# A change to a kernel

A Trainium2 kernel in raw Bass. Each change is traced through the code before it is run; then its result is given, and at the end why.

## The inputs

From the reference program:

~~~python
D_MODEL = 1024
BATCH = 1
SEQ = 512
DEPTH = 1
CHUNK = 64
N_META = 16
PAD = CHUNK - N_META
A_KDIM = 128
A_HEADS = D_MODEL // A_KDIM
A_FDIM = A_HEADS * A_KDIM
A_WIDTH = D_MODEL // 2
A_VDIM = A_WIDTH // A_HEADS
POOL_WINDOWS = (2, 4, 8, 16)
B_GROUPS = 4
B_WIDTH = D_MODEL // 2
B_GDIM = B_WIDTH // B_GROUPS
N_BRANCH = 2
SPLITS = (A_FDIM, 2 * A_FDIM, 2 * A_FDIM + A_WIDTH, 2 * A_FDIM + 2 * A_WIDTH,
          2 * A_FDIM + 2 * A_WIDTH + B_WIDTH, 2 * A_FDIM + 2 * A_WIDTH + B_WIDTH + D_MODEL)
IN_COLS = 2 * A_FDIM + 2 * A_WIDTH + B_WIDTH + N_BRANCH * D_MODEL
D_FF = ((8 * D_MODEL // 3 + 127) // 128) * 128
CONV_W = 3
EPS = 1e-6
DEPTH_2 = 2
HEAD_DIM = 64
N_Q_HEADS = 12
N_KV_HEADS_A = 4
N_MEM_HEADS = 4
N_MEM = 256
MIX_WIDTH = (N_Q_HEADS + N_MEM_HEADS) * HEAD_DIM
W_IN_A = (N_Q_HEADS + 2 * N_KV_HEADS_A + N_MEM_HEADS) * HEAD_DIM
W_IN_B = (3 * N_Q_HEADS + N_MEM_HEADS) * HEAD_DIM
WINDOW = 128
BLOCK = 128
GRID_W = 64
NA_ROWS_MAX = 8
NA_COLS = 16
def setup_inputs(seed=0):
    out = dict(first_inputs(seed))
    for name, value in second_inputs(seed + 1).items():
        if name != "x":
            out[name + "_2"] = value
    return out
def setup_inputs(seed=0):
    import zlib
    import numpy as np
    out = dict(_drawn_inputs(seed))
    spreads = {}
    factors = {'b_f': 8.0,
     'head_norm_g': 2.733,
     'conv_b': 8.0,
     'norm_mix_2': 6.479,
     'norm_ffn_2': 2.726,
     'norm_mem_2': 8.0,
     'norm_final_2': 2.875,
     'sink_a_2': 4.831}
    for name, (base, spread) in spreads.items():
        noise = np.random.default_rng([zlib.crc32(name.encode()), seed]).standard_normal(out[name].shape)
        drawn = base * np.exp(spread * noise) if base else spread * noise
        out[name] = __import__('jax').numpy.asarray(drawn.astype(out[name].dtype))
    for name, factor in factors.items():
        out[name] = (out[name] * factor).astype(out[name].dtype)
    return out
~~~

## The kernel

This version passes the check below. Parts that the changes do not touch are left out, as marked.

~~~python
from contextlib import ExitStack
import concourse.bass as bass
from concourse import mybir
from concourse.alu_op_type import AluOpType as ALU
ACT = mybir.ActivationFunctionType
AX = mybir.AxisListType
F32 = mybir.dt.float32
F32R = mybir.dt.float32r
U8 = mybir.dt.uint8
P = 128
D = 1024
KD = D // P
# ... lines 13 to 30 left out
HD = 64
VS = HD + 1
QH = 12
KVA = 4
MH = 4
AH = QH + MH
# ... lines 37 to 43 left out
def columns():
    at, n = {}, 0
    for name, width in (("lb0", 8), ("lb1", 8), ("norm1", 8), ("b_f", 8), ("head_g", 4), ("pool_scale", 4),
                        ("norm2", 8), ("conv_w", 3 * FT), ("conv_b", FT), ("final_g", 8), ("mix_g", 16),
                        ("ffn_g", 16), ("mem_g", 8), ("out_g", 8), ("sink", QH)):
        at[name] = n
# ... lines 50 to 52 left out
def constant_columns():
    at, n = {}, 0
    for name, width in (("ident", P), ("ones", P), ("eps", 1), ("slopes", QH), ("pair_ones", P), ("restart", T1),
                        ("first_counts", 64)):
        at[name] = n
# ... lines 58 to 60 left out
def build(nc, t):
    pc, cc = columns(), constant_columns()
    ctx = ExitStack()
    with ctx:
# ... lines 65 to 67 left out
        def sb(at, name, shape, dt=F32):
            size = 1 if dt == U8 else 4
            for n in shape[1:]:
                size *= n
            x = nc.alloc_sbuf_tensor_at(name, shape, dt, offset=at[0])
            at[0] += (size + 31) // 32 * 32
            return x
# ... lines 75 to 83 left out
        minus = sb(fixed, "minus", [P, 4])
# ... lines 85 to 93 left out
        at = [region]
# ... lines 95 to 102 left out
        at = [first_rows]
# ... lines 104 to 107 left out
        meta_rows = sb(at, "meta_rows", [META, D])
        meta_square = sb(at, "meta_square", [META, D])
        assert at[0] <= scratch
        x_square, x_product = sb([scratch], "x_square", [P, D]), sb([scratch + 4 * D], "x_product", [P, D])
        at = [scratch]
        sq = [sb(at, f"sq{i}", [P, T1]) for i in range(2)]
        acc = sb(at, "acc", [P, T1])
        rstd = sb(at, "rstd", [P, T1])
        sig = sb(at, "sig", [P, T1])
        row_scale = rstd
        mask_rows = nc.alloc_sbuf_tensor_at("mask_rows", [P, LEVELS * P + CONV - SEQ], F32, offset=at[0])
        pool_a = sb(at, "pool_a", [P, PADC + T1])
        pool_b = sb(at, "pool_b", [P, PADC + T1])
        at = [scratch + 5 * 4 * T1]
        zt = [sb(at, f"zt{i}", [P, T1]) for i in range(2)]
        ta = sb(at, "ta", [P, T1])
        tb = sb(at, "tb", [P, T1])
        at = [region + 2 * HEADS * 4 * T1]
        mix_hi = sb(at, "mix_hi", [P, KD, T1], F32R)
        mix_lo = sb(at, "mix_lo", [P, KD, T1], F32R)
        at = [region]
        g_hi = sb(at, "g_hi", [P, FH, T1], F32R)
        g_lo = sb(at, "g_lo", [P, FH, T1], F32R)
        ub = sb(at, "ub", [P, 4 + SEQ])
        cv = [sb(at, f"cv{i}", [P, T1]) for i in range(3)]
        si = sb(at, "si", [P, T1])
        gv = sb(at, "gv", [P, T1])
        ffn_end = at[0]
        mem_rows = sb(at, "mem_rows", [P, 2, D])
        mem_square = sb(at, "mem_square", [P, D])
        mem_stat = sb(at, "mem_stat", [P, 3, 2])
        k_lo_unused = region + 4 * SEQ * (AH + QH + KVA)
        at = [k_lo_unused]
        mk_raw = sb(at, "mk_raw", [P, 2 * MH, NMEM])
        spare_bias = at[0]
        mz_hi = sb(at, "mz_hi", [P, KD, NMEM], F32R)
        mz_lo = sb(at, "mz_lo", [P, KD, NMEM], F32R)
        ur, vr = cv[0], cv[1]
        memory_end = at[0]
        assert at[0] <= scratch
        out_rows = sb([ffn_end], "out_rows", [P, CHUNKS, D])
        at = [scratch + 5 * 4 * T1]
        mk_hi = sb(at, "mk_hi", [P, MH, NMEM], F32R)
# ... lines 151 to 157 stand in the diff
        rsum = [sb(at, f"rsum{i}", [P, 4]) for i in range(3)]
        rpb_last = sb(at, "rpb_raw2", [P, NMEM])
        at = [region]
        q_pair = sb(at, "q_pair", [P, AH, SEQ], F32R)
        y_heads = sb([region], "y_heads", [P, AH, SEQ])
        k_hi = sb(at, "k_hi", [P, QH, SEQ], F32R)
        k_lo = sb(at, "k_lo", [P, QH, SEQ], F32R)
        v_tok = sb(at, "v_tok", [P, 4, QH * VS])
        assert at[0] <= scratch
        scaled_heads = [sb([scratch + i * 4 * 2 * T1], f"scaled_heads{i}", [P, 2, SEQ]) for i in range(2)]
        att_scale = sig
        first_bias = sb([scratch], "bias0", [P, 3 * NMEM])
        ls_first = sb([scratch + 2 * 4 * T1], "ls0", [P, 4, 3 * P])
        assert 4 * 4 * 3 * P <= 3 * 4 * T1
        ls_second = [sb([tails[b]], f"ls1_{b}", [P, 3 * P]) for b in range(4)]
        rpb_raw = [sb([w_at[i] + 4 * UNIT], f"rpb_raw{i}", [P, NMEM]) for i in range(2)] + [rpb_last]
        assert at[0] <= scratch
        at = [fixed[0] - 2 * 4 * KD * T1]
        ls_third = sb(at, "ls2", [P, 4, 3 * P])
        last_bias = sb(at, "bias2", [P, 3 * NMEM])
        bias = [(first_bias, sb([(spare_bias, early_con)[l]], f"bias1_{l}", [P, 3 * NMEM]), last_bias)
                for l in range(2)]
        pts = [[sb(at, f"pts{i}_{b}", [P, blocks * P]) for b, blocks in enumerate((2, 3, 3, 2))] for i in range(2)]
        assert at[0] <= fixed[0]
        pin_hi, pin_lo = ([sb([region + slot * 4 * T1], f"pin_{kind}{g}", [P, T1], F32R) for g, slot in enumerate(slots)]
                          for kind, slots in (("hi", (3, 1, 11, 6)), ("lo", (7, 2, 5, 15))))
        at = [scratch]
        lf = sb(at, "lf", [P, T1])
        kk = sb(at, "kk", [P, T1])
        A = sb(at, "A", [P, T1])
        qe = sb(at, "qe", [P, SEQ])
        kd = sb(at, "kd", [P, 2 * META + 3 * P])
        X = [sb(at, f"X{i}", [P, SEQ]) for i in range(3)]
        kdt = sb(at, "kdt", [P, 4, P])
        og_sigma = [sb([at[0] - 4 * SEQ + i * 4 * T1], f"og_sigma{i}", [P, T1]) for i in range(2)]
        sc = sb(at, "sc", [P, SEQ])
        sc0 = sb(at, "sc0", [META, CONV - SEQ])
        st = sb(at, "st", [P, 4, VD])
        dec = sb(at, "dec", [P, 4])
        vh = sb(at, "vh", [P, CHUNKS, VD])
        vh0 = sb(at, "vh0", [META, VD])
        spare = sb(at, "spare", [P, 1])
# ... lines 200 to 205 stand in the diff
            return ps[i][:, :, 0:CONV // 2]
        def late(x):
            return x[:, QLO:T1]
        def two(x):
            return x.rearrange("p (b n) -> p b n", b=2)
        masks = all_masks[:, 0:LEVELS * P].rearrange("p (g l b) -> p g l b", g=2, l=LEVELS)
        meta_mask = all_masks[0:META, LEVELS * P + 2:]
        ident = con[:, cc["ident"]:cc["ident"] + P]
        ones = con[:, cc["ones"]:cc["ones"] + P]
        pair_ones = con[:, cc["pair_ones"]:cc["pair_ones"] + P]
        restart = con[:, cc["restart"]:cc["restart"] + T1]
        eps = con[:, cc["eps"]:cc["eps"] + 1]
        def vec(name, i=0):
            return par[:, bass.ds(pc[name] + i, 1)]
        def halves(x, l):
            h = 2 ** l
            v = x[:, META:T1].rearrange("p (n s h) -> p n s h", s=2, h=h)
            return v[:, :, 0, :], v[:, :, 1, :], v[:, :, 0, h - 1:h].to_broadcast([P, SEQ // (2 * h), h])
        def first_left(x, l):
            h = 2 ** l
            v = x[:, META:KEYS].rearrange("p (n s h) -> p n s h", s=2, h=h)
            return v[:, :, 0, :], v[:, :, 0, h - 1:h].to_broadcast([P, P // h, h])
        def last_left(x, l):
            h = 2 ** l
            v = x[:, KEYS:T1].rearrange("p (c n s h) -> p c n s h", c=2, s=2, h=h)
            return v[:, :, ::-1, 0, ::-1], v[:, :, ::-1, 0, h - 1:h].to_broadcast([P, 2, P // (2 * h), h])
        def keys_of(x, l):
            v = x[:, 0:2 * P].rearrange("p (n s h) -> p n s h", s=2, h=2 ** l)
            return v[:, :, 0, :], x[:, 0:2 * P].rearrange("p (c n s h) -> p c n s h", c=2, s=2, h=2 ** l)[:, :, :, 1, :]
        def queries_of(x, l):
            return x[:, 2 * P:].rearrange("p (n h) -> p n h", h=2 ** l)
        exchange = kdt[:, 0, :]
        def o_block(h, c):
            lo = (2 * (h % 2) + c // 2) * P
            return ps[3][c % 2 * VD:(c % 2 + 1) * VD, 0, lo:lo + P]
        def last_keys():
            return chunked(kk[:, KEYS:], 2)[:, :, ::-1]
        def chunked(x, n):
            return x.rearrange("p (c t) -> p c t", c=n)
        x_loaded = [sem(f"x_loaded{c}") for c in range(CHUNKS)]
        ident_loaded, meta_loaded, par_loaded = sem("ident_loaded"), sem("meta_loaded"), sem("par_loaded")
        const_loaded, late_loaded = sem("const_loaded"), sem("late")
        w_loaded = [sem("w_loaded0"), sem("w_loaded1")]
# ... lines 249 to 270 left out
            def at(self, name, count):
                return self.sems[name], count + self.base[name]
# ... lines 273 to 296 left out
        att_counts = {"mk_hi": 1, "mk_lo": 1, "scaled": 10, "q_hi": 10, "q_lo": 10, "va": 1, "vd": 1, "v23": 1, "s": 4 * AH, "ls": 4 * AH, "neg": AH, "exp": 4 * AH, "t": 4 * AH,
                      "pa": 3 * AH, "pd": AH, "y": AH, "sum": QH, "inv": AH, "out": AH, "bias": QH,
# ... lines 299 to 319 left out
            UNITS[name] = len(WIDTHS)
            WIDTHS += [width] * count
        FREED, so_far = {}, (0, 0)
        for name, a, b in ([("qf", 8, 8), ("v", 0, 1), ("pinog", 4, 4), ("gates", 8, 8),
                            ("out", 4, 4)] + [(f"{w}_{h}", c, c) for h in "ab" for w, c in (("up", FH), ("down", 4))]
                           + [x for l in range(2) for x in
                              [(f"qk{l}", (5, 7)[l], (5, 7)[l]), (f"out{l}", 4, 4)]
                              + [(f"{w}{l}_{h}", c, c) for h in "ab" for w, c in (("up", FH), ("down", 4))]]):
            FREED[name] = so_far
            so_far = (so_far[0] + a, so_far[1] + b)
        POOL_HEADS, NORM_HEADS = (0, 1, 2, 4), (3, 5, 7)
        O_READS = 5
        def x_of(h, l):
            return X[(LEVELS * h + l) % 3]
        def psv(tokens, i):
            return out516(i) if tokens == CONV else ps[i][:, 0, 0:tokens]
        def shaped(tokens, x):
            return two(x[:, 0:CONV]) if tokens == CONV else x[:, 0:tokens]
        def z_tile(x, k, tokens):
            return late(x[:, k, :]) if tokens == CONV else x[:, k, 0:tokens]
        def natural(x):
            return x.rearrange("p (r b c) -> p b r c", r=GRID_R, c=HB)
        def blocked(x):
            return x.rearrange("p (b r c) -> p b r c", r=GRID_R, c=HB)
        TURNED = ((slice(0, 7 * HD), slice(HD, SEQ)), (slice(7 * HD, SEQ), slice(0, HD)))
        def turned_blocks(x):
            return ((blocked(x)[:, 1:], slice(0, 7)), (blocked(x)[:, 0:1], slice(7, 8)))
        def banks(i):
            return (ps[1][:, 1, :], ps[2][:, 0, :], ps[2][:, 1, :])[i % 3]
        def z_bank(k):
            i, b = ((2, 0), (2, 1), (3, 0), (3, 1), (1, 0), (1, 1), (2, 0), (2, 1))[k]
            return ps[i][:, b, :]
        COPIES = {"act": (0, 1, 4, 5, 2, 3), "dve": (6, 7)}
        def x_copies(k):
            who = "act" if k in COPIES["act"] else "dve"
            return x_copied[who], COPIES[who].index(k) + 1
        def first_scale(column, rows=P):
            return stat[0:rows, 5, column:column + 1]
        def turned_memory(k):
            return ps[2 + k % 4 // 2][:, k % 2, k // 4 * NMEM:(k // 4 + 1) * NMEM]
        def ls(r, b):
            return (ls_first[:, b, :], ls_second[b][:, :], ls_third[:, b, :])[r]
        def memory_bank(m, c=0):
            i, b = (2, m % 4) if m % 4 < 2 else ((3, 1)[m // 4], c)
            return ps[i][:, b, 0:NMEM]
        def y_slot(head):
            return chunked(y_heads[:, head // 2 * 2, :], 4)[:, :, head % 2 * HD:(head % 2 + 1) * HD]
        def y_bank(r):
            return (ps[1][:, 0, :], ps[0][:, 1, :], ps[0][:, 0, :])[r][:, 0:4 * VS]
        def values_of(x, h0, heads):
            return x[:, h0 * VS:(h0 + heads) * VS].rearrange("p (h d) -> p h d", h=heads)[:, :, 0:HD]
        def by_head(x):
            return x.rearrange("p (h d) -> p h d", d=HD)
        def v_bank(l, half, c):
            if l == 0 or half:
                return ps[(0, 3)[c // 2]][:, c % 2, :]
            return ((ps[2], 0), (ps[2], 1), (ps[1], 1), (ps[1], 0))[c][0][:, (0, 1, 1, 0)[c], :]
        def turn_bank(k):
            i, b = ((1, 1), (2, 0), (2, 1), (0, 1), (3, 0), (3, 1), (1, 1), (2, 0))[k]
            return ps[i][:, b, :]
        HALF_SEQ, DONE = SEQ // 2, (KD - 1) * P
        def last_bank(m, half=0):
            i, b = (2, 1) if half else (2 + m % 4 // 2, m % 2)
            return ps[i][:, b, :]
        def last_z(m):
            return (ur, vr)[m % 2]
        def last_scale(c):
            return stat[:, 5, c:c + 1]
        def span(memory, b, l):
            return (0, NMEM) if memory or l else ((P, 2 * P), (0, 3 * P), (0, 3 * P), (0, 2 * P))[b]
        def key_block(memory, b, j, l):
            if memory:
                return j
            return (b + j) % 4 if l else max(b - 1, 0) + j
        def head_steps(eng, step, first=0, steps=AH + 3):
            for h in range(first, steps):
                step(h, h % 3, h, h // 3)
        def pieces(tokens):
            return (6, CONV // 6) if tokens == CONV else (4, P)
        def conv_outs(s):
            if s == 0:
                return [(ps[0][:, b, 0:CONV // 2], T1 - CONV + b * CONV // 2, CONV // 2) for b in range(2)]
            return [(ps[1][:, 0, 0:SEQ], META, SEQ)]
        def token_scale(l, c):
            return stat[:, (12, 5)[l], c:c + 1]
        def h_tile(tokens, k):
            return late(H[:, k, :]) if tokens == CONV else H[:, k, META:]
        def peeled(eng, count, body, this, after):
            if this == after:
                with eng.Fori(0, count) as i:
                    body(i, this)
            else:
                with eng.Fori(0, count - 1) as i:
                    body(i, this)
                body(count - 1, after)
        def after(name, count):
            n = UNITS[name] + count
            return WIDTHS[n] if n < len(WIDTHS) else None
        block = ctx.enter_context(nc.Block())
        def cols(w, c0, kt=KD, k0=0, width=P):
            return w[k0 * P:(k0 + kt) * P, bass.ds(c0, width)].rearrange("(k p) c -> p k c", p=P)
        def turn_of(level):
            return level + 1 if level <= 3 else level + 3
        @block.sync
        def _(sp):
            sp.dma_start(con[:, 0:P], t["constants"][:, 0:P]).then_inc(ident_loaded, 16)
# ... lines 426 to 496 left out
            for l in range(2):
                w = (t["w_in_a_2"], t["w_in_b_2"])[l][0]
                qkw = (QH + (KVA, QH)[l]) * HD
                vw = (KVA, QH)[l] * HD
# ... lines 501 to 515 left out
                if l == 1:
                    with sp.Fori(0, QH // 3 - 1) as g:
# ... lines 518 to 529 left out
        def _(pool):
# ... lines 531 to 600 left out
            for x, heads in ((v_tok, QH), (mv, MH)):
                for c in range(4):
                    pool.memset(x[:, c, :].rearrange("p (h d) -> p h d", h=heads)[:, :, HD:VS], 1.0)\
                        .then_inc(ones_set, 1)
            for l in range(2):
# ... lines 606 to 628 left out
                for h in range(2, QH):
# ... lines 630 to 639 left out
        def _(act):
# ... lines 641 to 732 left out
            def log_keys(h):
# ... lines 734 to 736 left out
                act.activation(chunked(B[:, KEYS:], 2), last_keys(), ACT.Ln, bias=tiny[:, :]).then_inc(mx["log_k"], 1)
# ... lines 738 to 781 left out
            def head(h):
# ... lines 783 to 805 left out
                act.activation(kdt[:, 1:, :], chunked(ps[2][:, 1, P:], 3), ACT.Copy).then_inc(mx["kdt"], 1)
# ... lines 807 to 820 left out
            def taken(p):
                act.wait_ge(mx["o"], 2 * p + 3)
                for g in range(2):
                    for odd in range(2):
                        act.activation(chunked(qf[g * VD:(g + 1) * VD, 4 * p, META:], CHUNKS)[:, odd::2, :],
                                       chunked(ps[3][odd * VD:(odd + 1) * VD, 0, g * 2 * P:(g + 1) * 2 * P], 2),
# ... lines 827 to 1018 left out
            def layer(l):
# ... lines 1020 to 1068 left out
                def exps(h, r, memory, blocks):
                    for b in blocks:
                        lo, width = span(memory, b, l)
                        act.activation(ls(r, b)[:, lo:lo + width], ls(r, b)[:, lo:lo + width], ACT.Exp,
                                       bias=neg_max[r][:, b:b + 1])\
                           .then_inc(s["exp"], 1)
                def copy(h, memory, b):
                    _, width = span(memory, b, l)
                    act.wait_ge(*s.at("t", 4 * h + (b + 1)))
                    act.wait_ge(*s.at("y", h - 1))
                    act.activation(pts[h % 2][b][:, 0:width], ps[3][:, b % 2, 0:width], ACT.Copy).then_inc(s["pa"], 1)
# ... lines 1080 to 1082 left out
                def step(h, r, n_, g):
                    mid, back = 1 <= n_ <= AH, 2 <= n_ < AH + 2
                    memory = n_ - 1 >= QH
                    if back:
                        copy(h - 2, n_ - 2 >= QH, 0)
                    if n_ == AH + 1:
                        turned_hi(0)
                    if mid:
                        act.wait_ge(*s.at("neg", h))
                        if l == 0 and not memory:
                            act.activation(sink_exp[(h - 1) % 4][:, :], neg_max[(r + 2) % 3][:, :], ACT.Exp,
                                           bias=vec("sink", h - 1))
                        exps(h - 1, (r + 2) % 3, memory, (0,))
                    for b in (1, 2):
                        if back:
                            copy(h - 2, n_ - 2 >= QH, b)
                        if n_ == AH + 1:
                            turned_hi(b)
                        if mid:
                            exps(h - 1, (r + 2) % 3, memory, ((1,), (2, 3))[b - 1])
# ... lines 1103 to 1125 left out
        def _(dve):
# ... lines 1127 to 1131 left out
            dve.memset(minus[:, :], -1.0)
# ... lines 1133 to 1243 left out
            def keys(h):
# ... lines 1245 to 1249 left out
                dve.tensor_scalar(last_keys(), chunked(qf[:, 2 * h + 1, KEYS:], 2), lbc[:, 2, h:h + 1],
# ... lines 1251 to 1297 left out
            def key_decays():
                last_two = A[:, META - 2:META].rearrange("p (g o) -> p g o", o=1)[:, ::-1]
                dve.tensor_tensor(chunked(kd[:, 0:2 * META], 2), last_two.to_broadcast([P, 2, META]),
                                  chunked(B[:, 0:META], 1).to_broadcast([P, 2, META]), ALU.add).then_inc(mx["kd_sub"], 1)
                ends = chunked(A[:, META:KEYS], 2)[:, :, P - 1:P].to_broadcast([P, 2, P])
                dve.tensor_tensor(chunked(kd[:, 2 * META:META + KEYS], 2), ends, chunked(B[:, META:KEYS], 2), ALU.add)
# ... lines 1304 to 1330 left out
            def head(h):
# ... lines 1332 to 1363 left out
                for g in range(2):
                    pair = slice(g * 2 * P, (g + 1) * 2 * P)
                    x = dve.tensor_tensor(chunked(sc[:, pair], 2), chunked(ps[2][:, 0, pair], 2),
# ... lines 1367 to 1564 left out
                    dve.tensor_tensor(tile, tile, ps[1][:, half, 0:HALF_SEQ], ALU.add).then_inc(last["add"], 1)
# ... lines 1566 to 1657 left out
            def layer(l):
# ... lines 1659 to 1697 left out
                    if l == 0 and m < KD:
                        final_scaled(m)
                    if m == 4:
                        dve.wait_ge(*s.at("mk_hi", 1))
                        dve.tensor_tensor(mk_lo[:, :, :], mk_raw[:, MH * l:MH * l + MH, :], mk_hi[:, :, :].bitcast(F32),
                                          ALU.subtract).then_inc(s["mk_lo"], 1)
                if l == 0:
                    rest_heads(2 * pairs - 1)
                n = UNITS[f"v{l}"]
                def values_taken(half, count, width):
                    if half == (0, 1)[l]:
                        dve.wait_ge(*s.at("v23", 1))
                    else:
                        dve.wait_ge(used, n + count * (half + 1) + 2)
                    for c in range(2, 4):
                        x = dve.tensor_scalar(values_of(v_tok[:, c, :], half * width // HD, width // HD),
                                              by_head(v_bank(l, half, c)[:, 0:width]), token_scale(l, c), 1.0,
                                              ALU.mult, ALU.mult)
                    x.then_inc(s["vd"], 1)
                if l == 0:
                    dve.wait_ge(att_loaded, 16)
                def scored(h, b):
                    dve.wait_ge(*s.at("s", 4 * h + (b + 1)))
                def biased(h, r, b):
                    lo, width = span(False, b, l)
                    at_ = (0, NMEM, NMEM, 2 * NMEM)[b] if l else lo
                    dve.tensor_tensor_reduce(ls(r, b)[:, lo:lo + width], banks(r + b)[:, 0:width],
                                             bias[l][r][:, at_:at_ + width], 1.0, 3 * NEG, ALU.add, ALU.max,
                                             row_max[r][:, b:b + 1]).then_inc(s["ls"], 1)
                def largest(h, r, b):
                    def pairs_of(x):
                        return x.rearrange("p (j k) -> p j k", j=2)
                    dve.tensor_tensor_reduce(pairs_of(ls(r, b)[:, 0:NMEM]), pairs_of(banks(r + b)[:, 0:NMEM]),
                                             ones.rearrange("p (o k) -> p o k", o=1).to_broadcast([P, 2, P]),
                                             1.0, 3 * NEG, ALU.mult, ALU.max, row_max[r][:, b:b + 1])\
                       .then_inc(s["ls"], 1)
                def copy(h, memory, b):
                    _, width = span(memory, b, l)
                    dve.wait_ge(*s.at("t", 4 * h + (b + 1)))
                    dve.wait_ge(*s.at("y", h - 1))
                    dve.tensor_copy(pts[h % 2][b][:, 0:width], ps[3][:, 1, 0:width]).then_inc(s["pd"], 1)
                def negated(h, r):
                    if l == 0:
# ... lines 1741 to 1748 stand in the diff
                    for b in blocks:
                        scored(h, b)
                        biased(h, h, b)
                    if 3 in blocks:
                        dve.wait_ge(*s.at("ls", 4 * h + 4))
                        negated(h, h)
                def turned_lo(k):
                    dve.wait_ge(*s.at("hi", k + 1))
                    dve.tensor_tensor(mix_lo[:, k, 0:SEQ], turn_bank(k), mix_hi[:, k, 0:SEQ].bitcast(F32),
                                      ALU.subtract).then_inc(s["lo"], 1)
                def step(h, r, n_, g):
                    banded, front, back, done = n_ < QH, n_ < AH, 2 <= n_ < AH + 2, n_ >= 4
                    back_memory = n_ - 2 >= QH
                    rb = (r + 1) % 3
                    summed = biased if banded else largest
                    if front:
                        dve.wait_ge(*s.at("t", 4 * h - 8))
                        if banded:
                            dve.wait_ge(*s.at("bias", h + 1))
                        scored(h, 0)
                    if front:
                        summed(h, r, 0)
                        scored(h, 1)
                        summed(h, r, 1)
                    if done:
                        y = chunked(y_bank((r + 2) % 3), 4)
                        sums, total = y[:, :, HD:VS], row_sum[h % 2][:, :].rearrange("p (c o) -> p c o", o=1)
                        factor = rsum[h % 3][:, :].rearrange("p (c o) -> p c o", o=1)
                        dve.wait_ge(*s.at("y", h - 3))
                        if l == 0 and n_ - 4 < QH:
                            dve.tensor_tensor(total, sums, sink_exp[h % 4][:, :].rearrange("p (c o) -> p c o", o=1), ALU.add)\
                               .then_inc(s["sum"], 1)
                            dve.wait_ge(*s.at("sum", h - 3))
                            dve.reciprocal(factor, total).then_inc(s["inv"], 1)
                        else:
                            dve.reciprocal(factor, sums).then_inc(s["inv"], 1)
                        dve.wait_ge(*s.at("inv", h - 3))
                        dve.tensor_tensor(y_slot(h - 4), y[:, :, 0:HD], factor.to_broadcast([P, 4, HD]), ALU.mult)\
                           .then_inc(s["out"], 1)
                    if front:
                        scored(h, 2)
                        dve.memset(carrier[:, :], 0.0)
                        summed(h, r, 2)
                        scored(h, 3)
                    if n_ == AH + 1:
                        turned_lo(0)
                    if back:
                        copy(h - 2, back_memory, 3)
                    if n_ == AH + 1:
                        turned_lo(1)
                        turned_lo(2)
                    if front:
                        summed(h, r, 3)
                        dve.wait_ge(*s.at("ls", 4 * h + 4))
# ... lines 1803 to 1810 stand in the diff
                    for i in range(count):
                        m = count * half + i
                        first = 8 * i // count
                        blocks = range(first % 4, first % 4 + 8 // count)
                        if final and i == count - 1:
                            front_blocks(1, blocks[:len(blocks) // 2])
                            values_taken(half, count, width)
                            front_blocks(1, blocks[len(blocks) // 2:])
                        elif final:
                            front_blocks(first // 4, blocks)
                        elif i == count - 1:
                            values_taken(half, count, width)
                        if not final or i < count - 1:
                            split_lo(n + m + 2, i % 2, WIDTHS[n + m + 2])
                        if l and m == 0:
                            rest_heads(2 * pairs - 1)
                head_steps(dve, step, 2, AH + 4)
                for k in range(3, KD):
                    turned_lo(k)
                split_lo(UNITS[f"out{l}"] + 1, 1)
                residual(f"out{l}", SEQ, norm_f[l], lambda k: vec("ffn_g", KD * l + k), order_in=l)
                if l == 0:
                    ffn("0", SEQ, ffn2[0], norm_a1, norm_f0, g=lambda k: vec("mix_g", KD + k), order_out=1)
                else:
                    ffn("1", SEQ, ffn2[1], None, norm_f1)
            layer(0)
            layer(1)
        @block.tensor
        def _(pe):
            uses = [0, 0]
            def column_halves(out, weights, moving, start, stop):
                for t in range(2):
                    x = pe.matmul(out[t * VD:(t + 1) * VD], weights[:, t * VD:(t + 1) * VD], moving, start=start, stop=stop)
                return x
            def products(s, k, w0, rhs_hi, rhs_lo, outs, first, last):
                rounded(s, k, w0, rhs_hi, rhs_lo, outs, first)
                return rest(s, k, w0, rhs_hi, outs, last)
            def rounded(s, k, w0, rhs_hi, rhs_lo, outs, first):
                for rhs, a in ((rhs_hi, first), (rhs_lo, False)):
                    for out, lo, width in outs:
                        pe.matmul(out, w_hi[s][:, w0 + k * P:w0 + (k + 1) * P], rhs[:, lo:lo + width],
                                  start=a, stop=False)
            def rest(s, k, w0, rhs_hi, outs, last):
                for out, lo, width in outs:
# ... lines 1855 to 2228 left out
            def merged_gemm(tile_ready):
# ... lines 2230 to 2258 left out
                def values(u, m):
                    s = (n + u) % 2
                    pe.wait_ge(lo_done, n + u + 3)
                    if m == 6:
                        pe.wait_ge(ps_free[1], freed[1] + 5)
                    for kk_ in range(4):
                        k = 4 * (m % 2) + kk_
                        for zz, ww, a, b in ((mz_hi, w_hi, k == 0, False), (mz_lo, w_hi, False, False),
                                             (mz_hi, w_lo, False, k == KD - 1)):
                            for c in range(2):
                                x = pe.matmul(memory_bank(m, c), zz[:, k, c * P:(c + 1) * P],
                                              ww[s][:, kk_ * NMEM:(kk_ + 1) * NMEM], start=a, stop=b)
                        if (m, kk_) == (6, 1):
                            pe.wait_ge(*norm_a0.at("acc", 2 * KD + 2))
                            for i, sums in enumerate((acc, sig)):
                                for c in range(4):
                                    y = pe.matmul(ps[2][:, 0, 4 * i + c:4 * i + c + 1], sums[:, c * P:(c + 1) * P],
                                                  ones[:, 0:1], start=True, stop=True)
                            y.then_inc(norm_a0["sum"], 1)
                        elif (m, kk_) == (7, 2):
                            norm_spread(norm_a0, SEQ)
                    return x
                for u, (kind, m) in enumerate(MERGED):
# ... lines 2282 to 2285 left out
                    else:
                        x = values(u, m)
# ... lines 2288 to 2296 left out
            def layer(l):
# ... lines 2298 to 2310 left out
                def scores(h, r, n_, b, kv):
                    memory = n_ >= QH
                    _, width = span(memory, b, l)
                    bank = banks(r + b)[:, 0:width]
                    lo = key_block(memory, b, 0, l) * P
                    hi, rest_ = (mk_hi, mk_lo) if memory else (k_hi, k_lo)
                    head = n_ - QH if memory else kv
                    if l and not memory and b == 3:
                        bank = chunked(bank, 2)
                        hi, rest_ = (chunked(x[:, head, :], 4)[:, ::-3] for x in (hi, rest_))
                    else:
                        hi, rest_ = (x[:, head, lo:lo + width] for x in (hi, rest_))
                    pe.matmul(bank, q_pair[:, n_, b * P:(b + 1) * P], hi, start=True, stop=False)
                    pe.matmul(bank, q_pair[:, n_, b * P:(b + 1) * P], rest_, start=False, stop=True).then_inc(s["s"], 1)
                for half in range((1, 2)[l]):
                    final = half == (0, 1)[l]
                    if l == 0 or half:
                        pe.wait_ge(ps_free[0], freed[0] + 1)
                    if l == 0:
                        pe.wait_ge(fin_x, KD)
                    for i in range(count):
                        pe.wait_ge(lo_done, n + count * half + i + 3)
                        first_unit, last_unit = l == 1 and not half and i == 0, final and i == count - 1
                        groups = ((0, 1, 2), (3,)) if first_unit else ((2, 3), (0, 1)) if last_unit else ((0, 1, 2, 3),)
                        scored = 0
                        for group in groups:
                            if group == (3,):
                                pe.wait_ge(ps_free[1], freed[1] + 1)
                            for kk_ in range(kt):
                                k = kt * i + kk_
                                for zz, ww, a, b in ((z_hi, w_hi, k == 0, False), (z_lo, w_hi, False, False),
                                                     (z_hi, w_lo, False, k == KD - 1)):
                                    for c in group:
                                        x = pe.matmul(v_bank(l, half, c)[:, 0:width], zz[:, k, c * P:(c + 1) * P],
                                                      ww[i % 2][:, kk_ * width:(kk_ + 1) * width], start=a, stop=b)
                                if last_unit and k == KD - 1:
                                    x.then_inc(s["v23"] if group == (2, 3) else used, 1)
                                if final and (not last_unit or kk_ % 2):
                                    h, block = divmod(kt * i + scored, 4)
                                    scored += 1
                                    if k == 0:
                                        if l:
                                            pe.wait_ge(*s.at("va", 1))
                                            pe.wait_ge(*s.at("vd", 1))
                                        pe.wait_ge(*s.at("q_lo", (9, 13)[l]))
                                    pe.wait_ge(*s.at("ls", 4 * h + (block - 2)))
                                    scores(h, h, h, block, (0, h)[l])
                        if not last_unit:
                            x.then_inc(used, 1)
                def turn(h, r, memory, b):
                    _, width = span(memory, b, l)
                    lo = span(memory, b, l)[0]
                    pe.wait_ge(*s.at("exp", 4 * h + (b + 1)))
                    pe.wait_ge(*(s.at("pd", h) if b == 1 else s.at("pa", 3 * h + (0, 0, 1, 2)[b])))
                    for j in range(width // P):
                        x = pe.transpose(ps[3][:, b % 2, j * P:(j + 1) * P],
                                         ls(r, b)[:, lo + j * P:lo + (j + 1) * P], ident)
                    x.then_inc(s["t"], 1)
                def values(h, r, memory, kv, n_):
                    pe.wait_ge(*s.at("out", h - 2))
                    pe.wait_ge(*s.at("pa", 3 * h + 3))
                    pe.wait_ge(*s.at("pd", h + 1))
                    for b in range(4):
                        _, width = span(memory, b, l)
                        for j in range(width // P):
                            block = key_block(memory, b, j, l)
                            if memory:
                                v = mv[:, 2 * l + block, (n_ - QH) * VS:(n_ - QH + 1) * VS]
                            else:
                                v = v_tok[:, block, kv * VS:(kv + 1) * VS]
                            x = column_halves(y_bank(r)[:, b * VS:(b + 1) * VS], pts[h % 2][b][:, j * P:(j + 1) * P], v,
                                              j == 0, j == width // P - 1)
                    x.then_inc(s["y"], 1)
                def y_turn(k):
                    pe.wait_ge(*s.at("out", 14 if k == 3 else 2 * k + 2))
                    if k >= 6:
                        pe.wait_ge(*s.at("lo", k - 5))
                    for c in range(4):
                        x = pe.transpose(turn_bank(k)[:, c * P:(c + 1) * P],
                                         y_heads[:, 2 * k, c * P:(c + 1) * P], ident)
                    x.then_inc(s["turned"], 1)
                def step(h, r, n_, g):
                    front, back = n_ < AH, 2 <= n_ < AH + 2
                    kv, last_kv = (h, h - 3) if l else (g, g - 1)
                    rb, memory = (r + 1) % 3, n_ - 2 >= QH
                    if n_ == 2:
                        pe.wait_ge(*s.at("vd", (1, 2)[l]))
                    for b in range(4):
                        if front:
                            pe.wait_ge(*s.at("ls", 4 * h + (b - 2)))
                        if back:
                            turn(h - 2, rb, memory, b)
                        if front:
                            scores(h, r, n_, b, kv)
                        if b == 1 and n_ >= 3:
                            if n_ == 3:
                                pe.wait_ge(*s.at("va", (1, 2)[l]))
                            values(h - 3, r, n_ - 3 >= QH, last_kv, n_ - 3)
                        if n_ == AH + 1:
                            y_turn(b)
                pe.wait_ge(*s.at("q_lo", (10, 14)[l]))
                pe.wait_ge(*s.at("mk_lo", 1))
                pe.wait_ge(ones_set, 8)
                head_steps(pe, step, 2)
                for k in (4, 5, 6):
                    y_turn(k)
                pe.wait_ge(*s.at("out", AH - 1))
                def out_tile(k):
                    if k == 5:
                        y_turn(7)
                    pe.wait_ge(*s.at("lo", k + 1))
                gemm(f"out{l}", SEQ, 4, mix_hi, mix_lo, KD, out_tile)
                ffn(str(l), SEQ, ffn2[l], norm_f[l])
            layer(0)
            layer(1)
def constants():
    import numpy as np
    cc = constant_columns()
    c = np.zeros((P, cc["all"]), np.float32)
    c[:, cc["ident"]:cc["ident"] + P] = np.eye(P)
    c[:, cc["ones"]:cc["ones"] + P] = 1
    c[:, cc["pair_ones"]:cc["pair_ones"] + P] = np.kron(np.eye(2), np.ones((VD, VD)))
    restart = np.ones(T1)
    restart[[0] + [META + P * i for i in range(CHUNKS)]] = 0
    c[:, cc["restart"]:cc["restart"] + T1] = restart
    counts = np.array([[1 / min(i + 1, w) for i in range(16)] for w in WINDOWS])
    c[:, cc["first_counts"]:cc["first_counts"] + 64] = counts.reshape(-1)
    c[:, cc["eps"]] = EPS
    c[:, cc["slopes"]:cc["slopes"] + QH] = -2.0 ** (-8.0 * np.arange(1, QH + 1) / QH)
    s, q = np.arange(P)[:, None], np.arange(P)[None, :]
    masks = np.zeros((P, 2, LEVELS, P // 2), np.float32)
    for l in range(LEVELS):
        h = 2 ** l
        inside = (s // (2 * h) == q // (2 * h)) & (s % (2 * h) < h)
        right = np.arange(P) % (2 * h) >= h
        masks[:, 0, l] = inside[:, right]
        masks[:, 1, l] = inside[::-1][:, right]
    meta = np.zeros((P, CONV - SEQ), np.float32)
    meta[0:META - 1, -2] = 1
    meta[0:META, -1] = 1
    return c, np.concatenate([masks.reshape(P, -1), meta], 1)
def attention_constants():
    import numpy as np
    a = np.zeros((P, 3 * P + 3 * 4 * HB), np.float32)
    distance = np.abs(np.arange(P)[:, None] + P - np.arange(3 * P)[None, :])
# ... lines 2456 to 2463 left out
def laid_out(inputs):
# ... lines 2465 to 2485 left out
    par[:, pc["sink"]:pc["sink"] + QH] = a["sink_a_2"][0][None]
# ... lines 2487 to 2509 left out
~~~

## The check

Each version is built for the chip and then run in the instruction-level simulator with its race detector on. The run must end, and the outputs must be finite and agree with the reference within bounds. A version can fail by a data race, a semaphore race, a deadlock, NaN or inf, wrong values, a read of memory that it has not written, or a refusal by the build. The simulator fills memory that was never written with NaN and refuses most reads of bytes that still belong to an earlier tile.

## Change 1, to the kernel above

~~~diff
--- before.py
+++ after.py
@@ -151,7 +151,6 @@
         mk_lo = sb(at, "mk_lo", [P, MH, NMEM], F32R)
         mv = sb(at, "mv", [P, 2 * 2, MH * VS])
         att_con = sb(at, "att_con", [P, 3 * P + 3 * 4 * HB])
-        row_max = [sb(at, f"row_max{i}", [P, 4]) for i in range(3)]
         neg_max = [sb(at, f"neg_max{i}", [P, 4]) for i in range(3)]
         row_sum = [sb(at, f"row_sum{i}", [P, 4]) for i in range(2)]
         sink_exp = [sb(at, f"sink_exp{i}", [P, 4]) for i in range(4)]
@@ -200,6 +199,7 @@
         pool_w = sb(at, "pool_w", [P, 4, P])
         B = sb(at, "B", [P, T1])
         ps = [ctx.enter_context(nc.psum_tensor(f"ps{i}", [P, 2, 512], F32)) for i in range(4)]
+        row_max = [ps[1][:, 0, 500 + 4 * i:504 + 4 * i] for i in range(3)]
         def out528(i):
             return ps[i][:, :, 0:HALF]
         def out516(i):
@@ -1741,8 +1741,8 @@
                         dve.scalar_tensor_tensor(neg_max[r][:, :], row_max[r][:, :], vec("sink", h), minus[:, :],
                                                  ALU.max, ALU.mult).then_inc(s["neg"], 1)
                     else:
-                        dve.scalar_tensor_tensor(neg_max[r][:, :], row_max[r][:, :], -2.0, row_max[r][:, :],
-                                                 ALU.mult, ALU.add).then_inc(s["neg"], 1)
+                        dve.scalar_tensor_tensor(neg_max[r][:, :], row_max[r][:, :], 1.0, minus[:, :],
+                                                 ALU.mult, ALU.mult).then_inc(s["neg"], 1)
                 def front_blocks(h, blocks):
                     dve.wait_ge(*s.at("bias", h + 1))
                     dve.wait_ge(*s.at("q_lo", 2 * pairs))
@@ -1803,8 +1803,8 @@
                         if banded:
                             negated(h, r)
                         else:
-                            dve.scalar_tensor_tensor(neg_max[r][:, :], row_max[r][:, :], -2.0, row_max[r][:, :],
-                                                     ALU.mult, ALU.add).then_inc(s["neg"], 1)
+                            dve.scalar_tensor_tensor(neg_max[r][:, :], row_max[r][:, :], 1.0, minus[:, :],
+                                                     ALU.mult, ALU.mult).then_inc(s["neg"], 1)
                 for half in range((1, 2)[l]):
                     count, width = ((2, KVA * HD), (4, 384))[l]
                     final = half == (0, 1)[l]
~~~

### Trace

1. Hunks in order.
 - Hunk 1 removes the three SBUF tensors `row_max0..2`, [P, 4] each. Later `sb(at, ...)` allocations in that list move down.
 - Hunk 2 defines `row_max[i] = ps[1][:, 0, 500 + 4*i:504 + 4*i]`: PSUM tensor ps[1], bank half 0, columns 500 to 511, all 128 partitions.
 - Hunk 3, in `negated` with l = 1: from `row_max*-2 + row_max` to `(row_max*1.0)*minus`.
 - Hunk 4, the memory heads: the same rewrite.

2. Space and names. Removing 3 × 32 bytes only shrinks the list. `row_max` is now defined after `ps`, and its printed uses are inside the later engine functions. Shape [P, 4] F32 is kept, and 500 + 4*2 + 4 = 512 ends exactly at the bank. No out-of-bounds access.

3. Are the new operands legal? The Trainium skill's PSUM page allows VectorE reads and 4-byte writes in PSUM, but at most one tensor input from there. The old `-2.0` form would have had two PSUM inputs; the new one reads `row_max[r]` and `minus`, the latter in SBUF. The sink form already reads `minus`. `biased` takes `banks(r + b)` from PSUM and `bias` from SBUF; `largest` takes `banks` and `ones`. Their accumulator output is now F32 in PSUM, a legal width. Closed.

4. Are the values the same? `-2x + x` is -x and `x * 1.0 * -1.0` is -x. `dve.memset(minus[:, :], -1.0)` runs early and layer 0 already uses it. Before each negation, `dve.wait_ge(*s.at("ls", 4 * h + 4))` covers the four column writes. Closed.

5. Who else writes columns 500 to 511 during attention? `y_bank(0)` is `ps[1][:, 0, :][:, 0:4 * VS]`, columns 0 to 259. `banks` uses ps[1] half 1 and both halves of ps[2]. `v_bank(1, 0, 3)` is ps[1] half 0 with width 384, columns 0 to 383. None of these overlap the maxima in bytes. `start=True` clears written-bits over the bank, not data, so the maxima would survive a start. Byte-level closure, but the bank is shared.

6. Can PE write that bank while DVE is using it? Each half is [512] F32 = 2 KiB, one bank. PE's `step(h, r, n_, g)` at b == 1 issues `scores(h, r, n_, 1, kv)` and then, from n_ = 3, `values(h - 3, r, ...)` into `y_bank(r)`. With `head_steps`, r = h % 3.
 - First trip, h = 2: n_ >= 3 is false, so there are no values.
 - h = 3, r = 0: `scores(3, 0, 3, 1, ...)` raises s to 4*3 + 2 = 14. PE next does `values(0, 0, ...)`, waiting for out at -2 + a base, pa 3 and pd 1. In layer 0 its widths are 1, 3, 3 and 2 blocks, each matmul split into two column halves: 18 matmuls into ps[1] half 0, over both 64-partition halves.
 - DVE at h = 3: `scored(3, 1)` waits for s = 14, which is raised before those matmuls. Then `summed(3, 0, 1)` writes `row_max[0][:, 1:2]`, column 501 of the same bank, on all four quadrants.

7. Does some wait separate them? pd 1 comes from `copy(0, ..., 3)` in DVE's step 2; pa 3 from ACT's copies of head 0. Both precede DVE's step 3, so PE need not wait for `ls` 14 before `values(0)`. The next `ls` wait, `4*h + (b - 2)` = 12 at b = 2, comes after the values and names an earlier block. In the other direction, DVE's block 1 waits only for s = 14; it does not wait for y. `dve.wait_ge(*s.at("y", h - 3))` protects the reading of y at n_ >= 4, not this write. Nothing orders the pair.

8. A middle trip, h = 6: PE writes `y_bank(0)` for head 3 while DVE writes columns 500 to 503 again after s = 26. A late trip, h = 15: head 12 goes to the same bank while `largest` writes its maxima. At h = 4 the y bank is ps[0] half 1, so there is no collision with `values` there. So one head in three is exposed, in both layers.

9. The PSUM page says TensorE writing and VectorE reading or writing one bank × quadrant at once raises a collision, even at disjoint columns, and that the guard must be by bank rather than address. Distinct columns therefore do not save step 6. Earlier or later gemm uses of ps[1] are partly left out and are not needed for this.

10. Weighing: arithmetic, operand rules and bytes hold. The unordered PE and DVE accesses to ps[1] bank 0 at h = 3 are released by the same score increment and recur every third head. The forecast is a PSUM bank conflict, reported as a data race; the remaining chance is that only byte overlap is checked.

Verdict before the run: it fails with a data race (chance of passing: 13 in 100).

### Result

The version failed with a data race.

~~~text
PsumBankConflict: PSUM bank conflict (core 0): PE WRITE(ps1) and the earlier DVE WRITE(ps1) both use PSUM bank 2, partitions 0-31, and nothing orders them: the earlier instruction is DVE instruction #949 and engine PE is only synchronized with DVE instructions through #948.
Prior Instruction I-5350 : DVE TENSOR_TENSOR_REDUCE_ADD_MAX out=[dt.float32@ls2_141_set+1152:[[1536, 128], [1, 256]], dt.float32@ps1_set+511:[[1024, 128], [1, 1]]] in=[dt.float32@ps2_set+512:[[1024, 128], [1, 256]], dt.float32@bias2_142_set:[[768, 128], [1, 256]], -3000000000000000300000000000000, 1] isa_opcode=174 verify=True op_name=TENSOR_TENSOR_REDUCE_ADD_MAX rd1_en=True subdim=0 shape=CustomDveShape.TTSS imm2=0.0 row=2 perf_max=0 stateful=False 
Current Instruction I-11024 :  PE Matmult wait:S[att_pd]>=2 out=[dt.float32@ps1_set:[[1024, 64], [1, 65]]] in=[dt.float32@v_tok_130_set:[[3120, 128], [1, 65]], dt.float32@pts0_0_145_set:[[256, 128], [1, 64]]] start_tensor_calc=True stop_tensor_calc=False tile_size=(128, 64) tile_position=(0, 0) 
~~~

## Trying a fix

Steps 6 to 9 found it; the reported pair is one block earlier. DVE's +511 is `row_max[2]` column 3, head 2; #948 is its preceding `pd` copy. PE's `ps1_set` write is `values(0)`, which precedes the `ls` 12 wait. With `row_max` and `y_bank(0)` both left in this bank, both directions need waits, since no printed wait orders either.

~~~diff
--- before.py
+++ after.py
@@ -1764,4 +1764,6 @@
                     if front:
                         dve.wait_ge(*s.at("t", 4 * h - 8))
+                        if r == 0:
+                            dve.wait_ge(*s.at("y", h - 2))
                         if banded:
                             dve.wait_ge(*s.at("bias", h + 1))
@@ -2406,4 +2408,6 @@
                             if n_ == 3:
                                 pe.wait_ge(*s.at("va", (1, 2)[l]))
+                            if r == 0:
+                                pe.wait_ge(*s.at("neg", min(h, AH)))
                             values(h - 3, r, n_ - 3 >= QH, last_kv, n_ - 3)
                         if n_ == AH + 1:
~~~

When r is 0, `neg` at h finishes every maximum through head h - 1 before `values(h - 3)`, and `y` at h - 2 finishes those values before head h's maxima. Neither wait needs the other's later work, so no printed cycle appears; `min(h, AH)` covers h = 18. No increments are added. The remaining risk is a left-out ACT reader of the bank, particularly around layer 1's front blocks. Chance of passing: 84 in 100.

The patched version passed the check.

The run confirms that the patched version passes; it was not run on a chip. The patch cures the fault and leaves `row_max` in PSUM. It gives up the overlap of `values(h - 3)` with the maxima on every third step. The two waits were tested only together, so neither is proven alone. Any use of this bank in the left-out lines is covered by the run alone. "one block earlier" in the cause is false: head 2's block 3 comes two blocks before head 3's block 1.

## Why change 1 failed

The message refuses a PE write and an earlier DVE write to one PSUM bank on the same partitions when nothing orders them. The Trainium skill's PSUM page gives the reason: such accesses to one bank × quadrant at the same time raise a collision, even at disjoint columns. Before the change `row_max` lay in SBUF, so the maxima and PE's `values` shared no bank, and these lines needed no order between them.

The trace in hindsight. Step 7 decided it: `pd` 1 and no `ls` wait covering the write. The reported pair is two blocks earlier than the trace's, whose own pair is likewise unordered by the printed waits (not run).

Step 6 is false in "1, 3, 3 and 2 blocks" and "18 matmuls": the second value of `span` is a width, so it is 2, 3, 3, 2, or 20 matmuls. Step 8's "columns 500 to 503 again after s = 26" is false: blocks 0 to 3 need 25, 26, 27 and 28. Its "one head in three is exposed" holds for PE's calls only: on DVE's side block 3 at h = 2, 5 and so on is exposed too, with the negation that reads its maxima, besides blocks 0 and 1 at h = 3, 6 and so on. Blocks 2 and 3 there wait for scores that PE issues after `values`, so they are ordered after it. Step 10's "released by the same score increment" does not describe the reported pair, which turns on `pd`. The result settles the doubt left in step 10: disjoint columns are refused.

To carry over. When a small buffer moves from SBUF into unused PSUM columns, list every access by another engine to the same bank and 32-partition quadrants, and find the wait or chain of waits that orders each pair, including writes issued just after the increment that the other engine waits for.
